# A change to a kernel

A Trainium2 kernel in Tile. Each change is traced through the code before it is run; then its result is given, and at the end why.

## The inputs

From the reference program:

~~~python
D_MODEL = 1024
BATCH = 1
SEQ = 512
DEPTH = 2
ATT_HEAD_DIM = 64
ATT_WIDTH = D_MODEL // 2
ATT_HEADS = ATT_WIDTH // ATT_HEAD_DIM
Q_BLOCK = 128
LRU_WIDTH = D_MODEL
LRU_BLOCK_DIM = 64
LRU_BLOCKS = LRU_WIDTH // LRU_BLOCK_DIM
LRU_CONV = 4
LRU_C = 8.0
RWKV_HEAD_DIM = 64
RWKV_WIDTH = D_MODEL // 2
RWKV_HEADS = RWKV_WIDTH // RWKV_HEAD_DIM
DECAY_LORA = 64
AAA_LORA = 64
GATE_LORA = 128
RWKV_GN_EPS = 64e-5
D_FF = ((8 * D_MODEL // 3 + 127) // 128) * 128
N_BRANCH = 3
N_SUB = 3
N_ADA = 3 * N_SUB
LN_EPS = 1e-5
DEEPNORM_ALPHA = (2 * DEPTH) ** 0.25
DEEPNORM_BETA = (8 * DEPTH) ** -0.25
ATT_COLS = 3 * ATT_WIDTH + ATT_HEADS
LRU_COLS = 2 * LRU_WIDTH
RWKV_COLS = 3 * RWKV_WIDTH + DECAY_LORA + AAA_LORA + GATE_LORA
GATE_COLS = N_BRANCH * D_MODEL
D_IN = ATT_COLS + LRU_COLS + RWKV_COLS + GATE_COLS
kernel_name = "hybrid_fox_rglru_rwkv7_macaron_deepnorm"
~~~

The reference program's inputs, by name, type and shape:

~~~text
x: float32 [1, 512, 1024]
c: float32 [1, 1024]
ada_w: float32 [2, 1024, 9216]
ada_b: float32 [2, 9216]
ln_g: float32 [2, 3, 1024]
ln_b: float32 [2, 3, 1024]
ffn_up: float32 [2, 2, 1024, 5632]
ffn_down: float32 [2, 2, 2816, 1024]
w_in: float32 [2, 1024, 8456]
fox_f_bias: float32 [2, 8]
lru_conv_w: float32 [2, 4, 1024]
lru_conv_b: float32 [2, 1024]
lru_ga_w: float32 [2, 16, 64, 64]
lru_ga_b: float32 [2, 1024]
lru_gx_w: float32 [2, 16, 64, 64]
lru_gx_b: float32 [2, 1024]
lru_lambda: float32 [2, 1024]
rwkv_mu: float32 [2, 1792]
rwkv_w0: float32 [2, 512]
rwkv_w2: float32 [2, 64, 512]
rwkv_a0: float32 [2, 512]
rwkv_a2: float32 [2, 64, 512]
rwkv_g2: float32 [2, 128, 512]
rwkv_k_k: float32 [2, 512]
rwkv_k_a: float32 [2, 512]
rwkv_r_k: float32 [2, 8, 64]
rwkv_gn_w: float32 [2, 512]
rwkv_gn_b: float32 [2, 512]
w_proj_a: float32 [2, 512, 1024]
w_proj_b: float32 [2, 1024, 1024]
w_proj_c: float32 [2, 512, 1024]
w_out: float32 [2, 1024, 1024]
~~~

## The kernel

This version passes the check below. Parts that the changes do not touch are left out, as marked.

~~~python
import math
from contextlib import ExitStack
import concourse.bass as bass
import concourse.tile as tile
from concourse import mybir
from concourse._compat import with_exitstack
from concourse.masks import make_identity
F32 = mybir.dt.float32
F32R = mybir.dt.float32r
AF = mybir.ActivationFunctionType
ALU = mybir.AluOpType
PSUM = bass.MemoryType.PSUM
P = 128
S = 512
D = 1024
DFF = 2816
NT = S // P
KB = D // P
ALPHA = 4 ** 0.25
LN_EPS = 1e-5
U8 = mybir.dt.uint8
I32 = mybir.dt.int32
H = 8
DH = 64
NC = S // 64
WBASE = {"raw": 3, "hi": 4}
WEXT = {"raw": 0, "hi": 5}
BANKS = {"g": 2, "s": 3, "r": 2, "c": 1}
WIDE = {"g": "ggrr", "s": "sssc"}
CHUNKS = (4, 4, 4, 5, 5)
GELU = math.sqrt(2 / math.pi)
EXPC = math.exp(-0.5)
GN_EPS = 64e-5
LRU_C = 8.0
GATED = 8
GBUF = 2
O_ATT, O_LRU, O_RWKV, O_GATE = 0, 1544, 3592, 5384
VECS = [("lru_conv_w", 32), ("lru_conv_b", 8), ("lru_ga_b", 8), ("lru_gx_b", 8), ("lru_lambda", 8),
        ("rwkv_mu", 14), ("rwkv_w0", 4), ("rwkv_a0", 4), ("rwkv_k_k", 4), ("rwkv_k_a", 4), ("rwkv_r_k", 4),
        ("rwkv_gn_w", 4), ("rwkv_gn_b", 4)]
HALVES = (("lru_ga_b", 8), ("lru_gx_b", 8), ("rwkv_w0", 4), ("rwkv_a0", 4))
class Trunk:
    def __init__(self, ctx, tc, a, out):
        self.tc, self.nc, self.a, self.out = tc, tc.nc, a, out
        self.bg = []
        self.n = 0
        self.on_pool = False
        self.wmode, self.wcount = "all", {"raw": -1, "hi": -1}
        self.cp = ctx.enter_context(tc.tile_pool(name="const", bufs=1))
        self.wp = ctx.enter_context(tc.tile_pool(name="weights", bufs=1))
        self.sp = ctx.enter_context(tc.tile_pool(name="small", bufs=3))
        self.pp = ctx.enter_context(tc.tile_pool(name="psum", bufs=1, space=PSUM))
        self.wide, self.turn = True, {"g": -1, "s": -1}
        self.dp = ctx.enter_context(tc.tile_pool(name="spill", bufs=1, space=bass.MemoryType.DRAM))
        self.xs = self.dp.tile([S, D], F32, name="xspill")
        self.gd = self.dp.tile([max(GATED, 1), P, S], F32, name="gspill")
        nc, cp = self.nc, self.cp
        self.hhi = cp.tile([P, KB, S], F32R, name="hhi")
        self.hlo = cp.tile([P, KB, S], F32R, name="hlo")
        self.ident = cp.tile([P, P], F32, name="ident")
        make_identity(nc, self.ident)
        self.ones = cp.tile([P, P], F32, name="ones")
        nc.vector.memset(self.ones, 1.0)
        self.mhalf = cp.tile([P, 8], F32, name="mhalf")
        nc.vector.memset(self.mhalf, -0.5)
    def masks(self):
        nc, cp = self.nc, self.cp
        with self.tc.tile_pool(name="mk", bufs=1) as mp:
            s = mp.tile([P, 64], I32, name="mk_s")
            t = mp.tile([P, 64], I32, name="mk_t")
            x = mp.tile([P, 64], I32, name="mk_x")
            e = mp.tile([P, 64], I32, name="mk_e")
            f = mp.tile([P, 64], I32, name="mk_f")
            nc.gpsimd.iota(s, pattern=[[0, 64]], base=0, channel_multiplier=1)
            nc.gpsimd.iota(t, pattern=[[1, 64]], base=0, channel_multiplier=0)
            nc.vector.tensor_scalar(out=s, in0=s, scalar1=63, scalar2=None, op0=ALU.bitwise_and)
            nc.vector.tensor_tensor(out=x, in0=s, in1=t, op=ALU.bitwise_xor)
            self.mq = cp.tile([P, 6, 64], U8, name="mq")
            self.mt = cp.tile([P, 6, 64], U8, name="mt")
            for l in range(6):
                nc.vector.tensor_scalar(out=e, in0=x, scalar1=l, scalar2=None, op0=ALU.arith_shift_right)
                nc.vector.tensor_scalar(out=e, in0=e, scalar1=1, scalar2=None, op0=ALU.is_equal)
                for pos, m in ((t, self.mq), (s, self.mt)):
                    nc.vector.tensor_scalar(out=f, in0=pos, scalar1=l, scalar2=1, op0=ALU.arith_shift_right,
                                            op1=ALU.bitwise_and)
                    nc.vector.tensor_tensor(out=f, in0=f, in1=e, op=ALU.bitwise_and)
                    nc.vector.tensor_copy(m[:, l, :], f)
            nc.vector.tensor_tensor(out=e, in0=t, in1=s, op=ALU.is_gt)
            nc.vector.tensor_tensor(out=f, in0=t, in1=s, op=ALU.is_ge)
            self.amask = cp.tile([P, 2, P], F32, name="amask")
            for par in range(2):
                r0, a0 = (0, 64) if par == 0 else (64, 0)
                nc.vector.tensor_copy(self.amask[:, par, r0 : r0 + 64], f)
                nc.vector.tensor_copy(self.amask[:, par, a0 : a0 + 64], e)
        self.id64 = cp.tile([P, 64], F32, name="id64")
        nc.vector.tensor_copy(self.id64[0:64], self.ident[0:64, 0:64])
        nc.vector.tensor_copy(self.id64[64:P], self.ident[64:P, 64:P])
        self.hones = cp.tile([P, P], F32, name="hones")
        nc.vector.memset(self.hones, 0.0)
        nc.vector.memset(self.hones[0:64, 0:64], 1.0)
        nc.vector.memset(self.hones[64:P, 64:P], 1.0)
        self.causal = cp.tile([P, P], F32, name="causal")
        nc.vector.memset(self.causal, 0.0)
        nc.gpsimd.affine_select(out=self.causal, in_=self.causal, pattern=[[-1, P]], compare_op=ALU.is_ge,
                                fill=-1e30, base=0, channel_multiplier=1)
    def nm(self, s):
        self.n += 1
        return f"{s}_{self.n}"
    def ps(self, tag):
        if self.wide:
            self.turn[tag] = i = (self.turn[tag] + 1) % 4
            tag = WIDE[tag][i]
        return self.pp.tile([P, 512], F32, tag=tag, bufs=BANKS[tag], name=self.nm("p" + tag))
    def open_res(self):
        self.res = ExitStack()
        self.lp = self.res.enter_context(self.tc.tile_pool(name=self.nm("res"), bufs=1, reuse_waits="tile"))
        self.xt = self.lp.tile([P, NT, D], F32, name=self.nm("xt"))
        self.gb = self.lp.tile([P, D], F32, name=self.nm("gb"))
        self.lng = self.lp.tile([P, D], F32, name=self.nm("lng"))
        self.lnb = self.lp.tile([P, D], F32, name=self.nm("lnb"))
    def slot(self, kind):
        nb, ne = WBASE[kind], WEXT[kind]
        if self.wmode == "base" or not ne:
            return self.wp, nb
        if self.wmode == "ext":
            return self.we, ne
        i = self.wcount[kind] = (self.wcount[kind] + 1) % (nb + ne)
        return (self.wp, nb) if i < nb else (self.we, ne)
    def open_we(self):
        self.wes = ExitStack()
        self.we = self.wes.enter_context(self.tc.tile_pool(name=self.nm("we"), bufs=1, reuse_waits="tile"))
        self.ap = self.we
    def raw(self, *aps):
        pool, n = self.slot("raw")
        t = pool.tile([P, 2048], F32, tag="raw", bufs=n, name=self.nm("raw"))
        views, o = [], 0
        for ap in aps:
            k, c = ap.shape[1], ap.shape[2]
            v = t[:, o : o + k * c].rearrange("p (k c) -> p k c", k=k)
            self.nc.sync.dma_start(out=v, in_=ap)
            views.append(v)
            o += k * c
        return views
    def split_w(self, v, pool=None, bufs=None):
        k, c = v.shape[1], v.shape[2]
        if pool is None:
            pool, bufs = self.slot("hi")
        hi = pool.tile([P, k, c], F32R, tag="hi", bufs=bufs, name=self.nm("hi"))
        lo = pool.tile([P, k, c], F32R, tag="lo", bufs=bufs, name=self.nm("lo"))
        self.nc.scalar.activation(hi, v, AF.Copy)
        eng = self.nc.gpsimd if self.on_pool else self.nc.vector
        eng.tensor_tensor(out=lo, in0=v, in1=hi.bitcast(F32), op=ALU.subtract)
        return hi, lo
    def mm3(self, ps, lhi, llo, rhi, rlo, start, stop):
        mm = self.nc.tensor.matmul
        mm(out=ps, lhsT=lhi, rhs=rhi, start=start, stop=False)
        mm(out=ps, lhsT=lhi, rhs=rlo, start=False, stop=False)
        mm(out=ps, lhsT=llo, rhs=rhi, start=False, stop=stop)
    def bg_step(self, n=1):
        for _ in range(n):
            while self.bg:
                try:
                    next(self.bg[0])
                    break
                except StopIteration:
                    self.bg.pop(0)
            if not self.bg:
                return
    def bg_drain(self):
        while self.bg:
            self.bg_step()
    def load_c(self):
        nc = self.nc
        c8 = self.lp.tile([P, D], F32, tag="tmp", bufs=1, name="c8")[0:KB, 0:P]
        nc.sync.dma_start(out=c8, in_=self.a["c"].rearrange("o (k p) -> (o k) p", p=P))
        ps = self.ps("s")
        nc.tensor.transpose(ps[:, 0:KB], c8, self.ident[0:KB, 0:KB])
        self.cact = self.cp.tile([P, KB], F32, name="cact")
        nc.scalar.activation(self.cact, ps[:, 0:KB], AF.Silu)
    def ada_start(self, l, v, acc):
        self.nc.gpsimd.memset(acc, 0.0)
        self.nc.sync.dma_start(out=acc[0:1, :], in_=self.a["ada_b"][l : l + 1, v * D : (v + 1) * D])
        return acc
    def ada(self, l, v, dst, add, mul, acc=None):
        nc = self.nc
        w = self.a["ada_w"][l, :, v * D : (v + 1) * D].rearrange("(k p) f -> p k f", p=P)
        acc = self.ada_start(l, v, self.ap.tile([P, D], F32, tag="acc", bufs=1, name=self.nm("acc"))) if acc is None else acc
        for kk in range(KB // 2):
            (r,) = self.raw(w[:, 2 * kk : 2 * kk + 2, :])
            for i in range(2):
                k = 2 * kk + i
                nc.vector.scalar_tensor_tensor(out=acc, in0=r[:, i, :], scalar=self.cact[:, k : k + 1], in1=acc,
                                               op0=ALU.mult, op1=ALU.add)
            yield
        ps = self.ps("s")
        for k in range(KB):
            nc.tensor.matmul(out=ps[:, k : k + 1], lhsT=acc[:, k * P : (k + 1) * P],
                             rhs=self.ones[:, 0:1], start=True, stop=True)
        nc.scalar.activation(dst, ps[:, 0:KB], AF.Copy, bias=add, scale=mul)
        yield
    def spread(self, g):
        for h in range(2):
            ps = self.ps("s")
            for i in range(4):
                k = 4 * h + i
                self.nc.tensor.matmul(out=ps[:, i * P : (i + 1) * P], lhsT=g[:, k : k + 1].to_broadcast([P, P]),
                                      rhs=self.ident, start=True, stop=True)
            self.nc.vector.tensor_copy(self.gb[:, h * 512 : (h + 1) * 512], ps)
    def col(self, name):
        return self.cp.tile([P, KB], F32, tag=name, bufs=2, name=self.nm(name))
    def rstd(self, ssum, n, eps):
        w = ssum.shape[1]
        v = self.sp.tile([P, w], F32, tag=f"var{w}", bufs=3 if w == 1 else 2, name=self.nm("var"))
        self.nc.vector.tensor_scalar(out=v, in0=ssum, scalar1=1.0 / n, scalar2=eps, op0=ALU.mult, op1=ALU.add)
        r = self.sp.tile([P, w], F32, tag=f"rstd{w}", bufs=3 if w == 1 else 2, name=self.nm("rstd"))
        self.nc.gpsimd.tensor_tensor(out=r, in0=v, in1=self.mhalf[:, 0:w], op=ALU.pow)
        return r
    def stats(self, x, s):
        nc = self.nc
        nm = self.sp.tile([P, 1], F32, tag="nm", name=self.nm("nm"))
        nc.vector.tensor_scalar(out=nm, in0=s, scalar1=-1.0 / D, scalar2=None, op0=ALU.mult)
        junk = self.lp.tile([P, D], F32, tag="xn", bufs=2, name=self.nm("junk"))
        ss = self.sp.tile([P, 1], F32, tag="ss", name=self.nm("ss"))
        nc.scalar.activation(junk, x, AF.Square, bias=nm, accum_out=ss)
        return nm, self.rstd(ss, D, LN_EPS)
    def modulate(self, t, s, sub):
        self.affine(t, self.turned(self.normed(t, s), "s"), *self.mods[sub])
    def normed(self, t, s):
        nc = self.nc
        x = self.xt[:, t, :]
        nm, r = self.stats(x, s)
        nr = self.sp.tile([P, 1], F32, tag="nr", name=self.nm("nr"))
        nc.vector.tensor_tensor(out=nr, in0=nm, in1=r, op=ALU.mult)
        xn = self.lp.tile([P, D], F32, tag="xn", bufs=2, name=self.nm("xn"))
        nc.scalar.activation(xn, x, AF.Identity, bias=nr, scale=r)
        return xn
    def turned(self, xn, tag):
        pss = [self.ps(tag), self.ps(tag)]
        for k in range(KB):
            self.nc.tensor.transpose(pss[k // 4][:, k % 4 * P : (k % 4 + 1) * P], xn[:, k * P : (k + 1) * P], self.ident)
        return pss
    def affine(self, t, pss, sc1, sh, g):
        nc = self.nc
        hf = self.lp.tile([P, KB, P], F32, tag="hf", bufs=1, name=self.nm("hf"))
# ... lines 245 to 255 left out
    def load_ln(self, l, s):
        nc = self.nc
        nc.sync.dma_start(out=self.lng, in_=self.a["ln_g"][l, s : s + 1, :].broadcast_to([P, D]))
        nc.sync.dma_start(out=self.lnb, in_=self.a["ln_b"][l, s : s + 1, :].broadcast_to([P, D]))
    def finish(self, t, pss, nxt, add_alpha):
        nc = self.nc
        x = self.xt[:, t, :]
        tmp = self.lp.tile([P, D], F32, tag="tmp", bufs=1, name=self.nm("tmp"))
        s2 = self.sp.tile([P, 2], F32, tag="s2", name=self.nm("s2"))
# ... lines 265 to 269 left out
        s = self.sp.tile([P, 1], F32, tag="s", name=self.nm("s"))
# ... lines 271 to 273 left out
        s = self.sp.tile([P, 1], F32, tag="s", name=self.nm("s"))
# ... lines 275 to 282 left out
    def token_major(self, acc, lhs, rhs, first, last, kbs, by_tile, then=None):
        todo = [(t, k) for t in range(NT) for k in kbs] if by_tile else [(t, k) for k in kbs for t in range(NT)]
        for t, k in todo:
            tk = slice(t * P, (t + 1) * P)
            (ahi, alo), (whi, wlo) = lhs(k), rhs(k)
            for h in range(2):
                c = slice(h * 512, (h + 1) * 512)
                self.mm3(acc[t][h], ahi[:, tk], alo[:, tk], whi[:, 0, c], wlo[:, 0, c], k == first, k == last)
            if by_tile and k == last and t:
                then(t - 1)
        if by_tile:
            then(NT - 1)
    def accumulators(self, early):
        tags = [early] * 2 + ["g" if early == "s" else "s"] * 2
        return [[self.ps(tag), self.ps(tag)] for tag in tags]
    def ffn(self, l, f, sub, nxt, begin):
        nc = self.nc
        up = self.a["ffn_up"][l, f].rearrange("(k p) f -> p k f", p=P)
        down = self.a["ffn_down"][l, f].rearrange("(k p) f -> p k f", p=P)
        with self.tc.tile_pool(name=self.nm("ffn"), bufs=1, reuse_waits="tile") as fp:
            def up_load(b, n):
                u, g = (up[:, :, o + b * P : o + (b + n) * P] for o in (0, DFF))
                if n == 2:
                    (u,), (g,) = self.raw(u), self.raw(g)
                else:
                    u, g = self.raw(u, g)
                return [[r[:, :, i * P : (i + 1) * P] for r in (u, g)] for i in range(n)]
            def up_mm(pss, ws, a, b):
                for ps, w in zip(pss, ws):
                    self.gemm_part(ps, w, a, b)
            def up_act(pss, hi, lo):
                su = fp.tile([P, S], F32, tag="su", bufs=2, name=self.nm("su"))
                nc.scalar.activation(su, pss[0], AF.Silu)
                nc.vector.tensor_tensor(out=su, in0=pss[1], in1=su, op=ALU.mult)
                self.split_act(su, hi, lo)
            b0 = 0
            for c, n in enumerate(CHUNKS):
# ... lines 320 to 323 left out
                ahi = fp.tile([P, n, S], F32R, tag="ahi", name=self.nm("ahi"))
                alo = fp.tile([P, n, S], F32R, tag="alo", name=self.nm("alo"))
# ... lines 326 to 358 left out
                for j in range(0, n, 2):
                    m = min(2, n - j)
                    (r,) = self.raw(down[:, b0 + j : b0 + j + m, :])
                    for i in range(m):
                        if last and j + i == WEXT["hi"]:
# ... lines 364 to 367 left out
                def evict(t):
                    x = self.xt[:, t, :]
                    tmp = self.lp.tile([P, D], F32, tag="tmp", bufs=1, name=self.nm("tmp"))
                    for h in range(2):
                        cc = slice(h * 512, (h + 1) * 512)
                        nc.vector.tensor_tensor(out=tmp[:, cc], in0=acc[t][h], in1=self.gb[:, cc], op=ALU.mult)
                        nc.vector.scalar_tensor_tensor(out=x[:, cc], in0=x[:, cc], scalar=ALPHA if c == 0 else 1.0,
                                                       in1=tmp[:, cc], op0=ALU.mult, op1=ALU.add)
# ... lines 376 to 380 left out
    def load_vecs(self, l):
        nc, cp = self.nc, self.cp
        rows = sum(n for _, n in VECS)
        vcol = cp.tile([P, rows], F32, tag="vcol", bufs=2, name=self.nm("vcol"))
        self.voff = {}
        t = self.lp.tile([P, D], F32, tag="tmp", bufs=1, name=self.nm("vrow"))[0:rows, 0:P]
# ... lines 387 to 401 left out
        omu = cp.tile([P, 14], F32, tag="omu", bufs=2, name=self.nm("omu"))
        oka = cp.tile([P, 4], F32, tag="oka", bufs=2, name=self.nm("oka"))
# ... lines 404 to 406 left out
        half = cp.tile([P, 24], F32, tag="vhalf", bufs=2, name=self.nm("vhalf"))
# ... lines 408 to 414 left out
    def vec(self, name, i, n=1):
        o = self.voff[name] + i
        return self.vcol[:, o : o + n]
    def tanh_half(self, out, src, name, i):
        o = sum(n for k, n in HALVES[: [k for k, _ in HALVES].index(name)]) + i
        self.nc.scalar.activation(out, src, AF.Tanh, bias=self.vhalf[:, o : o + 1], scale=0.5)
    def softplus_neg(self, y, pool, tag):
        nc = self.nc
        shape = list(y.shape)
        T = lambda n: pool.tile(shape, F32, tag=tag + n, name=self.nm(tag + n))
# ... lines 425 to 437 left out
        nc.vector.tensor_tensor(out=p, in0=p, in1=e, op=ALU.add)
        return p
    def gemm_fm(self, w, ps):
        self.gemm_part(ps, self.split_w(w), 0, S)
    def gemm_part(self, ps, ws, a, b):
        hi, lo = ws
        for k in range(KB):
            self.mm3(ps[:, a:b], hi[:, k, :], lo[:, k, :], self.hhi[:, k, a:b], self.hlo[:, k, a:b], k == 0, k == KB - 1)
    def shift(self, ps, i, dst):
        nc = self.nc
        nc.scalar.activation(dst, ps, AF.Copy, scale=self.omu[:, i : i + 1])
        nc.vector.scalar_tensor_tensor(out=dst[:, 1:S], in0=ps[:, 0 : S - 1], scalar=self.vec("rwkv_mu", i),
                                       in1=dst[:, 1:S], op0=ALU.mult, op1=ALU.add)
    def split_act(self, src, hi, lo):
        self.nc.scalar.activation(hi, src, AF.Copy)
        self.nc.vector.tensor_tensor(out=lo, in0=src, in1=hi.bitcast(F32), op=ALU.subtract)
    def rwkv_pair(self, l, p, rp):
        nc = self.nc
        V = lambda name: self.vec("rwkv_" + name, p)
        Z = lambda n: rp.tile([P, S], F32, tag="z", bufs=7, name=self.nm(n))
        T1 = lambda n, shape: rp.tile(shape, F32, tag=n, bufs=1, name=self.nm(n))
# ... lines 459 to 461 left out
        w2a2, g2 = T1("w2a2", [P, P]), T1("g2", [P, P])
# ... lines 463 to 472 left out
        L = Z("L")
# ... lines 474 to 481 left out
        Pp = T1("Pp", [P, NC, 65])
# ... lines 483 to 493 left out
        rn = self.sp.tile([P, 8], F32, tag="rn", bufs=2, name=self.nm("rn"))
# ... lines 495 to 504 left out
        AR = T1("AR", [P, NT, 4, 64])
# ... lines 506 to 515 left out
        pc = self.sp.tile([P, NC], F32, tag="pc", bufs=2, name=self.nm("pc"))
# ... lines 517 to 532 left out
        UV = T1("UV", [P, NC, P])
# ... lines 534 to 540 left out
        KT = T1("KT", [P, NC, P])
# ... lines 542 to 552 left out
        AM = T1("AM", [P, 2, NC, P])
# ... lines 554 to 568 left out
        Q = T1("Q", [P, 8, 64])
        T, Y = (Z(n).rearrange("p (u c) -> p u c", u=8) for n in "TY")
        for m in (Q, T):
            nc.gpsimd.tensor_copy(m, self.id64.unsqueeze(1).to_broadcast([P, 8, 64]))
        HV = ((slice(0, 64), 1, 0), (slice(64, P), 0, 64))
        def xt(half, u):
            r, par, c0 = HV[half]
            return AM[r, u // 4, 2 * (u % 4) + par, c0 : c0 + 64]
        def rounds(lhs, rhs, w=64, o=0):
            ps = [self.ps("r"), self.ps("r")]
            rows = [slice(64 * half + o, 64 * half + o + w) for half in range(2)]
            for u in range(8):
                for half in range(2):
                    mm(out=ps[half][rows[half], u * w : (u + 1) * w], lhsT=lhs(half, u), rhs=rhs(half, u), start=True, stop=True)
            return [ps[half][rows[half], 0 : 8 * w].rearrange("p (u c) -> p u c", u=8) for half in range(2)]
        def pred(dst, mask, src):
            for half in range(2):
                r = HV[half][0]
                nc.vector.copy_predicated(dst[r], mask[r].unsqueeze(1).to_broadcast([64, 8, 64]), src[half])
        of = lambda m: (lambda half, u: m[HV[half][0], u, :])
# ... lines 589 to 619 left out
        S0, SP, UX = T1("S0", [P, P]), T1("SP", [P, P]), T1("UX", [P, P])
# ... lines 621 to 651 left out
                    stt(out=S0[r, r], in0=pst[r], scalar=pc[r, c : c + 1], in1=SP[r, r], op0=ALU.mult, op1=ALU.add)
            nc.vector.tensor_copy(Yt[rv, t, :], px[rv])
            yield
        y3 = Yt.rearrange("p t (h v) -> p (t h) v", h=2)
        sm = self.sp.tile([P, 8], F32, tag="gsum", bufs=2, name=self.nm("gsum"))
        nc.vector.tensor_reduce(out=sm, in_=y3, op=ALU.add, axis=mybir.AxisListType.X)
        ts(out=sm, in0=sm, scalar1=-1.0 / DH, scalar2=None, op0=ALU.mult)
        bc = lambda v: v.unsqueeze(2).to_broadcast([P, 8, DH])
        tt(out=y3, in0=y3, in1=bc(sm), op=ALU.add)
        yq = Z("yq")
        act(yq, Yt.rearrange("p t c -> p (t c)"), AF.Square)
        sv = self.sp.tile([P, 8], F32, tag="gvar", bufs=2, name=self.nm("gvar"))
        nc.vector.tensor_reduce(out=sv, in_=yq.rearrange("p (g v) -> p g v", v=DH), op=ALU.add, axis=mybir.AxisListType.X)
        rg = self.rstd(sv, DH, GN_EPS)
        tt(out=y3, in0=y3, in1=bc(rg), op=ALU.mult)
        yield
        py = self.ps("r")
        for t in range(NT):
            nc.tensor.transpose(py[:, t * P : (t + 1) * P], Yt[:, t, :], self.ident)
        o = Z("o")
        act(o, py, AF.Identity, bias=V("gn_b"), scale=V("gn_w"))
        tt(out=o, in0=o, in1=bv, op=ALU.add)
        pg = self.ps("r")
        mm(out=pg, lhsT=g2, rhs=self.sgl, start=True, stop=True)
        tt(out=self.rout[:, p, :], in0=o, in1=pg, op=ALU.mult)
        yield
    def fox_prelude(self, l, ap):
        nc = self.nc
        (w,) = self.raw(self.w_in[:, :, 1536:1544])
        hi, lo = self.split_w(w)
        fb = ap.tile([P, H], F32, tag="fbias", name=self.nm("fbias"))
        nc.scalar.dma_start(out=fb, in_=self.a["fox_f_bias"][l : l + 1, :].broadcast_to([P, H]))
        ps = self.ps("s")
        for k in range(KB):
            self.mm3(ps[0:H, :], hi[:, k, :], lo[:, k, :], self.hhi[:, k, :], self.hlo[:, k, :], k == 0, k == KB - 1)
        yf = ap.tile([P, S], F32, tag="e", bufs=2, name=self.nm("yf"))[0:H, :]
        nc.vector.tensor_copy(yf, ps[0:H, :])
        ps = self.ps("s")
        for t in range(NT):
            nc.tensor.transpose(ps[:, t * H : (t + 1) * H], yf[:, t * P : (t + 1) * P], self.ident[0:H, 0:H])
        y = ap.tile([P, NT, H], F32, tag="fy", name=self.nm("fy"))
        nc.vector.tensor_tensor(out=y, in0=ps[:, 0 : NT * H].rearrange("p (t h) -> p t h", t=NT),
                                in1=fb.unsqueeze(1).to_broadcast([P, NT, H]), op=ALU.add)
        sp = self.softplus_neg(y, ap, "fsp")
        ps = self.ps("s")
        for t in range(NT):
            nc.tensor.transpose(ps[0:H, t * P : (t + 1) * P], sp[:, t, :], self.ident)
        nF = ap.tile([P, S], F32, tag="e", bufs=2, name=self.nm("nF"))[0:H, :]
        ones = self.ones[0:H, 0:1].to_broadcast([H, S])
        nc.vector.tensor_tensor_scan(out=nF, data0=ones, data1=ps[0:H, :], initial=0.0, op0=ALU.mult, op1=ALU.add)
        nc.vector.tensor_scalar(out=nF, in0=nF, scalar1=8.0, scalar2=None, op0=ALU.mult)
        self.nF = self.dp.tile([H, S], F32, tag="nF", bufs=2, name=self.nm("nFd"))
        nc.sync.dma_start(out=self.nF, in_=nF)
    def fox_pair(self, l, p, ap):
        nc = self.nc
        mm = nc.tensor.matmul
        qs = ap.tile([P, S], F32, tag="q", bufs=1, name=self.nm("q"))
        ks = ap.tile([P, S], F32, tag="k", bufs=1, name=self.nm("k"))
        vs = ap.tile([P, NT, P], F32, tag="v", bufs=1, name=self.nm("v"))
        nc.scalar.activation(qs, self.gemm("aq", p), AF.Copy)
        yield 5.2
        nc.vector.tensor_copy(ks, self.gemm("ak", p))
        yield 5.2
        vf = ap.tile([P, S], F32, tag="e", bufs=2, name=self.nm("vf"))
        nc.vector.tensor_copy(vf, self.gemm("av", p))
        pv = self.ps("s")
        for t in range(NT):
            nc.tensor.transpose(pv[:, t * P : (t + 1) * P], vf[:, t * P : (t + 1) * P], self.ident)
        nc.scalar.activation(vs.rearrange("p t c -> p (t c)"), pv, AF.Copy)
        yield 5.2
        ot = ap.tile([P, NT, P], F32, tag="ot", bufs=1, name=self.nm("ot"))
        for hh in range(2):
            h = 2 * p + hh
            r = slice(64 * hh, 64 * hh + 64)
            fb = ap.tile([P, S], F32, tag="fb", bufs=2, name=self.nm("fb"))
            nc.sync.dma_start(out=fb, in_=self.nF[h : h + 1, :].broadcast_to([P, S]))
            yield 0.9
            for i in range(NT):
                n = i * P
                fm = ap.tile([P, P], F32, tag="fm", bufs=2, name=self.nm("fm"))
                nc.gpsimd.tensor_tensor(out=fm, in0=fb[:, n : n + P], in1=self.causal, op=ALU.add)
                sc = self.ps("s")
                mm(out=sc[:, 0 : n + P], lhsT=qs[r, n : n + P], rhs=ks[r, 0 : n + P], start=True, stop=True)
                e = ap.tile([P, S], F32, tag="e", bufs=2, name=self.nm("e"))
                m = self.sp.tile([P, 2], F32, tag="mx", name=self.nm("mx"))
                nc.vector.tensor_tensor_reduce(out=e[:, n : n + P], in0=sc[:, n : n + P], in1=fm, scale=0.125,
                                               scalar=-3e38, op0=ALU.add, op1=ALU.max, accum_out=m[:, 0:1])
                last = m[:, 0:1]
                if i:
                    nc.vector.tensor_tensor_reduce(out=e[:, 0:n], in0=sc[:, 0:n], in1=fb[:, 0:n], scale=0.125,
                                                   scalar=last, op0=ALU.add, op1=ALU.max, accum_out=m[:, 1:2])
                    last = m[:, 1:2]
                nm = self.sp.tile([P, 1], F32, tag="nmx", name=self.nm("nmx"))
                nc.vector.tensor_scalar(out=nm, in0=last, scalar1=-1.0, scalar2=None, op0=ALU.mult)
                rs = self.sp.tile([P, 1], F32, tag="rsum", name=self.nm("rsum"))
                nc.scalar.activation(e[:, 0 : n + P], e[:, 0 : n + P], AF.Exp, bias=nm, accum_out=rs)
                nc.vector.reciprocal(rs, rs)
                yield 0.2 * (i + 1)
                pt = self.ps("s")
                for j in range(i + 1):
                    nc.tensor.transpose(pt[:, j * P : (j + 1) * P], e[:, j * P : (j + 1) * P], self.ident)
                et = ap.tile([P, S], F32, tag="et", bufs=2, name=self.nm("et"))
                if i % 2:
                    nc.scalar.activation(et[:, 0 : n + P], pt[:, 0 : n + P], AF.Copy)
                else:
                    nc.vector.tensor_copy(et[:, 0 : n + P], pt[:, 0 : n + P])
                po = self.ps("s")
                for j in range(i + 1):
                    mm(out=po[:, 0:64], lhsT=et[:, j * P : (j + 1) * P], rhs=vs[:, j, hh * 64 : hh * 64 + 64],
                       start=j == 0, stop=j == i)
                nc.vector.tensor_scalar(out=ot[:, i, hh * 64 : hh * 64 + 64], in0=po[:, 0:64], scalar1=rs, scalar2=None,
                                        op0=ALU.mult)
                yield 0.25 * (i + 1)
        po = self.ps("s")
        for t in range(NT):
            nc.tensor.transpose(po[:, t * P : (t + 1) * P], ot[:, t, :], self.ident)
        nc.scalar.activation(self.aout[:, p, :], po, AF.Copy)
        yield 0.5
    def mix_branches(self, l):
        nc = self.nc
        w = self.w_in
        self.wide, self.on_pool = False, True
        with self.tc.tile_pool(name=self.nm("rk"), bufs=1, reuse_waits="tile") as rp:
            self.reset = rp.tile([P, S], F32, tag="reset", name=self.nm("reset"))
            nc.gpsimd.memset(self.reset, 1.0)
            nc.gpsimd.memset(self.reset.rearrange("p (c t) -> p c t", c=NC)[:, :, 0:1], 0.0)
            self.lora = rp.tile([P, S], F32, tag="lora", name=self.nm("lora"))
            self.sgl = rp.tile([P, S], F32, tag="sgl", name=self.nm("sgl"))
            self.pend, self.early = {}, {}
            first = (("wl", 0), ("gl", 0), ("k", 0), ("aq", 0))
            for i, key in enumerate(first):
                ps = self.ps("g" if i < 2 else "s")
                self.early[key] = (ps, self.split_w(self.wcols(*key)))
                self.gemm_part(*self.early[key], 0, 256)
            for key in first:
                self.gemm_part(*self.early[key], 256, S)
            for i, dst in ((0, self.lora), (1, self.sgl)):
                self.shift(self.gemm(("wl", "gl")[i], 0), 12 + i, dst)
            nc.scalar.activation(self.lora[0:64, :], self.lora[0:64, :], AF.Tanh)
            nc.scalar.activation(self.sgl, self.sgl, AF.Tanh, scale=0.5)
            nc.gpsimd.tensor_scalar(out=self.sgl, in0=self.sgl, scalar1=0.5, scalar2=0.5, op0=ALU.mult, op1=ALU.add)
            A = (x for p in range(4) for x in self.rwkv_pair(l, p, rp))
            C = self.gates(l, rp)
            na, steps, ng = 0, 4 * 37, 0
            done, total = 0.0, 4 * 28.0 + 8 * 12.3
            for B in (self.fox(l), self.lru(l)):
                for cost in B:
                    done += cost
                    while na < steps * done / total:
                        with self.tc.high_priority(30):
                            next(A, None)
                        na += 1
                    while ng < GATED * done / total:
                        next(C, None)
                        ng += 1
            for _ in A:
                na += 1
            for _ in C:
                pass
            self.asteps = na
    def gates(self, l, rp):
        for n in range(GATED):
            (w,) = self.raw(self.w_in[:, :, O_GATE + n * P : O_GATE + (n + 1) * P])
            ps = self.ps("g")
            self.gemm_fm(w, ps)
            g = rp.tile([P, S], F32, tag="gate", bufs=GBUF, name=self.nm("gate"))
            self.nc.scalar.activation(g, ps, AF.Tanh, scale=0.5)
            self.nc.scalar.dma_start(out=self.gd[n], in_=g)
            yield
    def rcol(self, key, p):
        o = {"k": O_RWKV + 512, "r": O_RWKV, "v": O_RWKV + 1024, "wl": O_RWKV + 1536, "gl": O_RWKV + 1664,
             "aq": 0, "ak": 512, "av": 1024}[key] + p * P
        return self.w_in[:, :, o : o + P]
    def wcols(self, key, p):
        if (key, p) not in self.pend:
            other = {"k": ("r", p), "aq": ("ak", p), "v": ("v", p + 1), "av": ("av", p + 1), "wl": ("gl", 0)}[key]
            self.pend[key, p], self.pend[other] = self.raw(self.rcol(key, p), self.rcol(*other))
        return self.pend.pop((key, p))
    def gemm(self, key, p):
        if (key, p) in self.early:
            return self.early.pop((key, p))[0]
        ps = self.ps("g")
        self.gemm_part(ps, self.split_w(self.wcols(key, p)), 0, S)
        return ps
    def fox(self, l):
        with self.tc.tile_pool(name=self.nm("at"), bufs=1, reuse_waits="tile") as ap:
            self.fox_prelude(l, ap)
            yield 3.0
            for p in range(4):
                yield from self.fox_pair(l, p, ap)
    def lru(self, l):
        nc = self.nc
        act, tt, stt = nc.scalar.activation, nc.vector.tensor_tensor, nc.vector.scalar_tensor_tensor
        with self.tc.tile_pool(name=self.nm("lru"), bufs=1, reuse_waits="tile") as lp:
            bds = [[lp.tile([P, P], F32, tag=f"bd{i}{g}", name=self.nm("bd")) for g in range(2)] for i in range(2)]
            for t in bds[0] + bds[1]:
                nc.gpsimd.memset(t, 0.0)
            tiny = lp.tile([P, 1], F32, tag="tiny", name=self.nm("tiny"))
            nc.vector.memset(tiny, 1e-35)
            sp = self.softplus_neg(self.vec("lru_lambda", 0, 8), lp, "lsp")
            half = [lp.tile([P, 8], F32, tag=t, name=self.nm(t)) for t in ("cnh", "cposh")]
            for h, c in zip(half, (-LRU_C / 2, LRU_C / 2)):
                nc.vector.tensor_scalar(out=h, in0=sp, scalar1=c, scalar2=None, op0=ALU.mult)
            Z = lambda n: lp.tile([P, S], F32, tag="z", bufs=10, name=self.nm(n))
            for jj in range(0, KB, 2):
                pair = []
                for j in (jj, jj + 1):
                    bd = bds[j % 2]
                    for g, name in enumerate(("lru_ga_w", "lru_gx_w")):
                        for hh in range(2):
                            r = slice(64 * hh, 64 * hh + 64)
                            nc.sync.dma_start(out=bd[g][r, r], in_=self.a[name][l, 2 * j + hh])
                    wx, wy = self.raw(self.w_in[:, :, O_LRU + j * P : O_LRU + (j + 1) * P],
                                      self.w_in[:, :, O_LRU + D + j * P : O_LRU + D + (j + 1) * P])
                    px = self.ps("g")
                    self.gemm_fm(wx, px)
                    xc = Z("xc")
                    cw = lambda i: self.vec("lru_conv_w", i * 8 + j)
                    act(xc, px, AF.Identity, bias=self.vec("lru_conv_b", j), scale=cw(3))
                    for d in (1, 2, 3):
                        stt(out=xc[:, d:S], in0=px[:, 0 : S - d], scalar=cw(3 - d), in1=xc[:, d:S], op0=ALU.mult, op1=ALU.add)
                    yield 5.2
                    py = self.ps("g")
                    self.gemm_fm(wy, py)
                    yield 5.2
                    ge = Z("ge")
                    act(ge, py, AF.Square)
                    nc.vector.tensor_scalar(out=ge, in0=ge, scalar1=GELU * 0.044715, scalar2=GELU, op0=ALU.mult, op1=ALU.add)
                    tt(out=ge, in0=ge, in1=py, op=ALU.mult)
                    act(ge, ge, AF.Tanh)
                    stt(out=ge, in0=ge, scalar=1.0, in1=py, op0=ALU.add, op1=ALU.mult)
                    pr, pi = self.ps("s"), self.ps("s")
                    nc.tensor.matmul(out=pr, lhsT=bd[0], rhs=xc, start=True, stop=True)
                    nc.tensor.matmul(out=pi, lhsT=bd[1], rhs=xc, start=True, stop=True)
                    t, i, a = Z("t"), Z("i"), Z("a")
                    self.tanh_half(t, pr, "lru_ga_b", j)
                    self.tanh_half(i, pi, "lru_gx_b", j)
                    act(a, t, AF.Exp, bias=half[0][:, j : j + 1], scale=half[0][:, j : j + 1])
                    act(t, t, AF.Tanh, bias=half[1][:, j : j + 1], scale=half[1][:, j : j + 1])
                    stt(out=i, in0=i, scalar=1.0, in1=xc, op0=ALU.add, op1=ALU.mult)
                    a2 = xc
                    act(a2, a, AF.Square)
                    stt(out=t, in0=a2, scalar=1.0, in1=t, op0=ALU.add, op1=ALU.mult)
                    pair.append((j, ge, t, i, a))
                    yield 1.9
                for j, ge, t, i, a in pair:
                    act(t, t, AF.Sqrt, bias=tiny, scale=1.0 / 16)
                for j, ge, t, i, a in pair:
                    tt(out=i, in0=i, in1=t, op=ALU.mult)
                    nc.vector.tensor_tensor_scan(out=i, data0=a, data1=i, initial=0.0, op0=ALU.mult, op1=ALU.add)
                    nc.gpsimd.tensor_tensor(out=self.bout[:, j, :], in0=i, in1=ge, op=ALU.mult)
    def mix_merge(self, l):
        nc = self.nc
        br = ((self.a["w_proj_a"], 4, self.aout), (self.a["w_proj_b"], 8, self.bout), (self.a["w_proj_c"], 4, self.rout))
        self.wide, self.on_pool = True, False
        with self.tc.tile_pool(name=self.nm("mg"), bufs=1, reuse_waits="tile") as mp:
            m = mp.tile([P, KB, S], F32, tag="m", name=self.nm("m"))
            self.ap = mp
            for b, (wp, n, src) in enumerate(br):
                wp = wp[l].rearrange("(k p) f -> p k f", p=P)
                hi = [mp.tile([P, S], F32R, tag="ohi", bufs=8, name=self.nm("ohi")) for k in range(n)]
                lo = [mp.tile([P, S], F32R, tag="olo", bufs=8, name=self.nm("olo")) for k in range(n)]
                for k in range(n):
                    self.split_act(src[:, k, :], hi[k], lo[k])
                for jj in range(0, KB, 2):
                    c2 = slice(jj * P, (jj + 2) * P)
                    early = b * KB + jj < GATED
                    if not early:
                        (wg,) = self.raw(self.w_in[:, :, O_GATE + b * D + jj * P : O_GATE + b * D + (jj + 2) * P])
                    (wo,) = self.raw(wp[:, :, c2])
                    for i in range(2):
                        j = jj + i
                        ci = slice(i * P, (i + 1) * P)
                        g = mp.tile([P, S], F32, tag="gate", bufs=3, name=self.nm("gate"))
                        if early:
                            nc.sync.dma_start(out=g, in_=self.gd[b * KB + j])
                        else:
                            pg = self.ps("g")
                            self.gemm_fm(wg[:, :, ci], pg)
                            nc.scalar.activation(g, pg, AF.Tanh, scale=0.5)
                        po = self.ps("g")
                        whi, wlo = self.split_w(wo[:, :, ci])
                        for k in range(n):
                            self.mm3(po, whi[:, k, :], wlo[:, k, :], hi[k], lo[k], k == 0, k == n - 1)
                        if b == 0:
                            nc.vector.scalar_tensor_tensor(out=m[:, j, :], in0=g, scalar=1.0, in1=po, op0=ALU.add, op1=ALU.mult)
                        else:
                            nc.vector.scalar_tensor_tensor(out=g, in0=g, scalar=1.0, in1=po, op0=ALU.add, op1=ALU.mult)
                            nc.vector.tensor_tensor(out=m[:, j, :], in0=m[:, j, :], in1=g, op=ALU.add)
                        self.bg_step()
            for j in range(KB):
                nc.scalar.activation(self.hhi[:, j, :], m[:, j, :], AF.Copy, scale=0.5)
                nc.vector.scalar_tensor_tensor(out=self.hlo[:, j, :], in0=m[:, j, :], scalar=0.5,
                                               in1=self.hhi[:, j, :].bitcast(F32), op0=ALU.mult, op1=ALU.subtract)
    def mixer(self, l, nxt):
        nc = self.nc
        self.wmode = "base"
        self.vcol, self.omu, self.oka, self.vhalf = self.vecs[l]
        self.w_in = self.a["w_in"][l].rearrange("(k p) f -> p k f", p=P)
        with self.tc.tile_pool(name=self.nm("mix"), bufs=1, reuse_waits="tile") as self.mp:
            T = lambda n, k: self.mp.tile([P, k, S], F32, tag=n, name=self.nm(n))
            self.aout, self.rout, self.bout = T("aout", 4), T("rout", 4), T("bout", 8)
            self.mix_branches(l)
            self.mix_merge(l)
        self.open_res()
        self.open_we()
        self.load_ln(l, 1)
        for t in range(NT):
            nc.scalar.dma_start(out=self.xt[:, t, :], in_=self.xs[t * P : (t + 1) * P, :])
        wo = self.a["w_out"][l].rearrange("(k p) f -> p k f", p=P)
        self.bg_drain()
        self.spread(self.mods[l, 1][2])
        self.wmode = "ext"
        with self.tc.tile_pool(name=self.nm("wx"), bufs=1, reuse_waits="tile") as xp:
            acc = self.accumulators("s")
            ws = []
            for k in range(0, KB, 2):
                (r,) = self.raw(wo[:, k : k + 2, :])
                ws += [self.split_w(r[:, i : i + 1, :], *((xp, KB - WEXT["hi"]) if k + i >= WEXT["hi"] else ()))
                       for i in range(2)]
            self.token_major(acc, lambda k: (self.hhi[:, k, :], self.hlo[:, k, :]), lambda k: ws[k], 0, KB - 1,
                             range(KB), True, lambda t: self.finish(t, acc[t], nxt, ALPHA))
        self.wmode = "base"
    def ada_job(self, l, sub, accs=(None, None)):
        sh, sc1, g = self.col("sh"), self.col("sc1"), self.col("gate")
        yield from self.ada(l, 3 * sub, sh, 0.0, 1.0, accs[0])
        yield from self.ada(l, 3 * sub + 1, sc1, 1.0, 1.0, accs[1])
        self.mods[l, sub] = (sc1, sh, g)
        yield from self.ada(l, 3 * sub + 2, g, 0.0, 1.0 if sub == 1 else 0.5)
        self.ready.add((l, sub))
    def run(self, plan):
        nc = self.nc
        self.mods, self.ready, self.vecs = {}, set(), {}
        self.open_res()
        self.open_we()
        l, sub = plan[0]
        self.load_c()
        accs = [self.ada_start(l, 3 * sub + i, self.lp.tile([P, D], F32, tag=tag, bufs=1, name=self.nm("acc")))
                for i, tag in enumerate(("tmp", "hf"))]
        for t in range(NT):
            nc.sync.dma_start(out=self.xt[:, t, :], in_=self.a["x"][0, t * P : (t + 1) * P, :])
        pss = []
        for t in range(NT):
            s = self.sp.tile([P, 1], F32, tag="s", name=self.nm("s"))
            junk = self.lp.tile([P, D], F32, tag="xn", bufs=2, name=self.nm("junk"))
            nc.scalar.activation(junk, self.xt[:, t, :], AF.Copy, accum_out=s)
            xn = self.normed(t, s)
            if t < 3:
                pss.append(self.turned(xn, "sgg"[t]))
        self.bg.append(self.ada_job(l, sub, accs))
        while plan[0] not in self.mods:
# ... lines 1003 to 1029 left out
_INS = ["x", "c", "ada_w", "ada_b", "ln_g", "ln_b", "ffn_up", "ffn_down", "w_in", "fox_f_bias",
# ... lines 1031 to 1033 left out
DEPTH = 2
PLAN = [(l, s) for l in range(DEPTH) for s in range(3)]
@with_exitstack
def trunk(ctx: ExitStack, tc: tile.TileContext, a, out, plan=PLAN):
    Trunk(ctx, tc, a, out).run(plan)
def kernel(**inputs):
# ... lines 1040 to 1044 left out
    for name in _INS:
        v = np.ascontiguousarray(inputs[name])
        arrays[f"in_{name}_dram"] = v
        a[name] = nc.dram_tensor(f"in_{name}_dram", v.shape, mybir.dt.from_np(v.dtype), kind="ExternalInput").ap()
    out = nc.dram_tensor("out_0_dram", (S, D), F32, kind="ExternalOutput").ap()
    with tile.TileContext(nc) as tc:
        trunk(tc, a, out)
    r = run_bass_kernel_spmd(nc, [arrays], core_ids=[0])
    return r.results[0]["out_0_dram"].reshape(1, S, D)
~~~

## The check

Each version is built for the chip and then run in the instruction-level simulator with its race detector on. The run must end, and the outputs must be finite and agree with the reference within bounds. A version can fail by a data race, a semaphore race, a deadlock, NaN or inf, wrong values, a read of memory that it has not written, or a refusal by the build. The simulator fills memory that was never written with NaN and refuses most reads of bytes that still belong to an earlier tile. Tile gives a tile its slot at its first write; tiles of one tag take their slots in the order in which the code first writes them, while other ready work may be reordered; a deadlock over slots is found when the kernel is built. The race detector takes semaphore waits and drains, with what follows from them, as order. Queue order serves between TensorE's matmuls and transposes, except in the row-tile case below; on another engine it does not order a compute instruction's write after an earlier compute instruction's read, whatever the distance. It also counts as data races, when nothing orders them, two engines on one PSUM bank and 32-partition quadrant, reads included; two matmuls from different row tiles of one tiling mode into one bank and quadrant; and two Pool instructions in which different Q7 cores both read or both write the same 16 partitions, the cores being counted from each operand's start partition. A wait on an engine's compute instruction covers its earlier compute instructions. Most reads of SBUF or PSUM bytes last written under another tensor's name are refused, padding included.

## Change 1, to the kernel above

~~~diff
--- before.py
+++ after.py
@@ -32,7 +32,7 @@
 EXPC = math.exp(-0.5)
 GN_EPS = 64e-5
 LRU_C = 8.0
-GATED = 8
+GATED = 20
 GBUF = 2
 O_ATT, O_LRU, O_RWKV, O_GATE = 0, 1544, 3592, 5384
 VECS = [("lru_conv_w", 32), ("lru_conv_b", 8), ("lru_ga_b", 8), ("lru_gx_b", 8), ("lru_lambda", 8),
~~~

### Trace

1. The diff has one hunk: `GATED` goes from 8 to 20. It touches the DRAM tile `self.gd` of shape `[max(GATED, 1), P, S]`, the trip count of `gates` (column slice, "raw", "hi"/"lo", PSUM tag "g", `rp` tag "gate" with `GBUF` slots), the pacing loop `while ng < GATED * done / total`, and `early = b * KB + jj < GATED` in `mix_merge`.

2. Shapes and space. `gd` becomes [20, 128, 512] fp32, 5 MiB of DRAM. No SBUF or PSUM tag changes size or `bufs`. In `gates`, n=19 reads columns 5384+2432=7816 to 7944; D_IN = 1544+2048+1792+3072 = 8456, so the slice is in range.

3. Index agreement. `gates` writes `gd[n]` from gate columns n*P. `mix_merge` reads `gd[b * KB + j]`, and the late path uses `b * D + jj * P` = (8b+jj)*P, the same block. For b=0 and b=1, n=0..15 are all early. For b=2, jj=0 gives 16 and jj=2 gives 18, early, reading 16..19; jj=4 gives 20, not early, so `wg` is loaded afresh. The top index read is 19, and it is written. Both paths apply `Tanh, scale=0.5` to `hhi`/`hlo` products; `hhi` is rewritten only after the `br` loop. `for _ in C: pass` finishes all 20 stores before `mix_merge` is traced, and `gd` is a pool tile with tracked accesses.

4. Pacing. total = 112 + 98.4 = 210.4. Fox yields: 3.0, then per pair 15.6 + 2*(0.9+2.0+2.5) + 0.5 = 26.9, so fox ends at 110.6; lru adds 12.3 per j, ending at 209.0. Gate n is traced after the first yield with done > n*total/GATED. Old spacing 26.3; new spacing 10.52: 0, 10.52, 21.04, 31.56, 42.08, 52.6, 63.12, 73.64, 84.16, 94.68, 105.2, then 115.72 to 199.88.

5. Question: can a gate's PSUM tile wait on a slot whose reader stands behind it? Here `wide` is False, so "g" has 2 slots. Gate 0 follows the prelude yield in both versions; early "wl"/"gl" were already read by `shift`. Each gate's `ps` is read by its `activation` before its `yield`. In fox, each `gemm` result is copied before the next yield. In lru, `py` is held across `yield 5.2`, so one slot is taken and the gate uses the other: gate 12 (126.24) lands after done=122.9+5.2=128.1, behind `px` of j=1, already read. Gate 13 (136.76) lands at 140.4, likewise; gate 15 (157.8) falls at 147.5+10.4=157.9, with `py` open. It takes the other slot. The old version had the same position at n=6 (157.8), and at most one gate fires per yield since no cost exceeds 10.52. The `gemm` calls of `rwkv_pair` lie in lines left out.

6. Question: the "raw" tag. `mixer` sets `wmode = "base"`, so 3 slots. Tiles held over yields: `wcols` loads two column blocks in one raw tile, and the second stays in `pend`. "av" pairs with `("av", p+1)`: the tile loaded in pair 0's third step stays until pair 1's third step; "aq"/"ak" is held over one yield in pairs 1 to 3; "k"/"r" and "v"/"v p+1" are also held over yields on the rwkv side; lru holds `wx, wy` over one yield. A gate's raw is a further tile of that tag, and tiles of a tag are first written in code order. A cycle forms if three tiles are held when the gate's load is traced, since their release is traced later on ScalarE/Pool and depends on later work.

7. Run of the placements. Pair 1 starts at 29.9; yields at 35.1 (after aq), 40.3, 45.5. At 35.1, held are the av0/av1 tile (loaded at step ending 18.6) and the aq1/ak1 tile (ak1 pending). Gate 3 (31.56) now fires at 35.1. Old gate 1 (26.3) fired inside pair 0's attention, with only av held from fox. For pair 3, starting 83.7, the aq yield is 88.9: old gate 3 (78.9) fired before it, new gate 8 (84.16) fires at it, holding av2/av3 and aq3/ak3.

8. The third holder. At 35.1, A has advanced to na ≥ 148*35.1/210.4 = 24.7, so 25 steps, inside rwkv pair 0 (37 steps each). "v" for p=0 pairs with `("v", 1)`, so once pair 0 takes v, that raw stays pending until pair 1, after step 37. At step 25 that makes three held tiles: av, aq1/ak1, v0/v1. The line calling `gemm("v", p)` is left out; `rcol` and `wcols` print the key and pairing, and v is needed before the chunk rounds. With three held, gate 3's raw is a fourth tile.

9. Does it close? The v and av tiles are released only far later. The aq1/ak1 tile is released by `split_w` of ak1, traced after the gate. Its "hi"/"lo" tiles come after the gate's "hi"/"lo" in first-write order for the tag, and the gate's `hi` write needs the gate's raw load, which needs a slot. Gate raw waits on ak1's split, ak1's split waits on the gate's split: a cycle. In the old version no gate fell at 35.1, and ak1 needs no new raw, so it ran through.

10. Weighing. Indices, space and values close in steps 2, 3 and 5. The raw-slot cycle at gate 3 holds on every schedule provided v1 is pending at step 25, and a slot deadlock is found at build. The forecast is a deadlock.

Verdict before the run: it deadlocks (chance of passing: 12 in 100).

### Result

The version deadlocked.

~~~text
DeadlockException: Deadlock detected!
Tile Pp_1067_6132 (needed by I-6133, InstMemset from kernel.py::483) is waiting for a slot of tag 'Pp' of pool 'rk_485' (bufs=1); all of that tag's slots are held by Pp_788_4769.
Tile raw_700_4335 (needed by I-4336, InstDMACopy from kernel.py::140) is waiting for a slot of tag 'raw' of pool 'weights' (bufs=3); all of that tag's slots are held by raw_549_3576, raw_575_3727, raw_691_4243.
Tile fm_755_4655 (needed by I-4656, InstTensorTensor from kernel.py::732) is waiting for a slot of tag 'fm' of pool 'at_504' (bufs=2); all of that tag's slots are held by fm_732_4601, fm_741_4620.
Tile fb_896_5317 (needed by I-5318, InstDMACopy from kernel.py::727) is waiting for a slot of tag 'fb' of pool 'at_504' (bufs=2); all of that tag's slots are held by fb_731_4599, fb_783_4756.
Tile S0_1244_7077 (needed by I-7081, InstMemset from kernel.py::622) is waiting for a slot of tag 'S0' of pool 'rk_485' (bufs=1); all of that tag's slots are held by S0_1001_5759.
Tile UV_1141_6397 (needed by I-6398, InstMemset from kernel.py::534) is waiting for a slot of tag 'UV' of pool 'rk_485' (bufs=1); all of that tag's slots are held by UV_856_5038.
Tile Q_1178_6563 (needed by I-6566, InstTensorCopy from kernel.py::572) is waiting for a slot of tag 'Q' of pool 'rk_485' (bufs=1); all of that tag's slots are held by Q_869_5115.
Tile g2_1042_6050 (needed by I-6053, InstDMACopy from kernel.py::466) is waiting for a slot of tag 'g2' of pool 'rk_485' (bufs=1); all of that tag's slots are held by g2_774_4704.
Tile w2a2_1293_7436 (needed by I-7438, InstDMACopy from kernel.py::464) is waiting for a slot of tag 'w2a2' of pool 'rk_485' (bufs=1); all of that tag's slots are held by w2a2_1041_6049.
If the tiles on a line above must be live at the same time, raise bufs= for their tag or give some of them another tag.
  line 1050, in kernel: with tile.TileContext(nc) as tc:
~~~

## Trying a fix

Steps 6 to 9 found it. In the message, `raw_700_4335`, needed by I-4336 at kernel.py line 140, waits behind `raw_549_3576`, `raw_575_3727` and `raw_691_4243`: likely the gate's load behind three pending tiles. A gate must start only while a slot is free.

~~~diff
--- before.py
+++ after.py
@@ -802,5 +802,5 @@
                             next(A, None)
                         na += 1
-                    while ng < GATED * done / total:
+                    while cost < 5 and len(self.pend) < 3 and ng < GATED * done / total:
                         next(C, None)
                         ng += 1
~~~

Each entry of `pend` stands for one half-used raw tile, so fewer than three entries leave a slot. `cost < 5` also skips the lru yields that hold `wy` or `py`. Delayed gates catch up later, and the last loop over `C` still writes all 20. The remaining risk is a PSUM tile of tag "g" that left-out rwkv lines might hold over a yield, or another race from the shifted gates. One held tile still leaves a bank, so passing is likely. Chance of passing: 82 in 100.

The patched version passed the check.

The run confirms that the gates no longer close the "raw" cycle; the patched version was not run on a chip. It cures the fault for the check, and all 20 gates are still written, some later than the new pacing asked. `cost < 5` bars gates at fox's gemm yields as well as lru's, including the yield of gate 8 (88.9). Neither condition was tested alone. That fewer than three entries of `pend` leave a slot rests in part on left-out lines: it takes `rwkv_pair` to hold no raw tile over a yield outside `pend`.

## Why change 1 failed

The deciding rule is Tile's: tiles of one tag are first written in the order of the code. Each pending raw tile is freed only by a `split_w` whose "hi" tile follows the gate's "hi", and that one needs the gate's load. At `GATED = 8` the fox gates fell at the first yields past 0, 26.3, 52.6, 78.9 and 105.2, none at the aq yields 35.1 and 88.9.

On a chip. The build stops while the instructions are being ordered, so no program exists and nothing reaches a chip.

The trace in hindsight. Steps 7 to 9 decided it: gate 3 lands at 35.1 with three raw tiles held, and the "hi" order closes the cycle. Step 8 rested on the left-out call for "v"; the message supports it.

Step 8's "37 steps each" is likely false. g2_774, likely rwkv pair 1's, precedes fb_783, which is traced after done = 50.9, when 36 steps have run (148*50.9/210.4 = 35.8). Pair 0 therefore has at most 35 steps; step 25 still lies inside it. Step 8's "after step 37" falls with it. Step 9's "far later" is false for av: av1 is split in the fox step right after ak1's, the one ending at 45.5, though that split too follows the gate's in "hi" order.

Step 5 rested partly on left-out `gemm` calls. The patched version does not test its placements in lru, because it starts no gate at a 5.2 yield; it shows only that the positions it uses meet no "g" cycle.

To carry over. When a constant changes where one generator is interleaved with others, list each new position and count the tiles of the shared tag still pending there against `bufs`. If the tag is full and every release must come after a tile of another shared tag that itself waits for the newcomer, the build deadlocks.
